# A change to a kernel

A Trainium2 kernel in raw Bass. Each change is traced through the code before it is run; then its result is given, and at the end why.

## The inputs

From the reference program:

~~~python
D_MODEL = 1024
BATCH = 1
SEQ = 2048
DEPTH = 1
MIX_WIDTH = D_MODEL
HGRN_WIDTH = D_MODEL // 2
HGRN_EXPAND = 128
HGRN_HEADS = HGRN_WIDTH // HGRN_EXPAND
HGRN_DV = HGRN_WIDTH // HGRN_HEADS
HGRN_CHUNK = 64
FOX_WIDTH = MIX_WIDTH - HGRN_WIDTH
FOX_HEAD_DIM = 64
FOX_HEADS = FOX_WIDTH // FOX_HEAD_DIM
Q_BLOCK = 128
D_FF = 4 * D_MODEL
NORM_EPS = 1e-6
SPLIT_SIZES = (HGRN_WIDTH, HGRN_WIDTH, HGRN_WIDTH, HGRN_WIDTH,
               FOX_WIDTH, FOX_WIDTH, FOX_WIDTH, FOX_HEADS)
IN_COLS = sum(SPLIT_SIZES)
SPLIT_POINTS = tuple(int(v) for v in np.cumsum(SPLIT_SIZES)[:-1])
kernel_name = "hymba_hgrn2_fox_hybrid"
_drawn_inputs = setup_inputs
def setup_inputs(seed: int = 0) -> dict:
    key = jax.random.key(seed)
    ks = jax.random.split(key, 12)
    f32 = jnp.float32
    x = jax.random.normal(ks[0], (BATCH, SEQ, D_MODEL), f32)
    lower_bounds = 0.1 * jax.random.normal(ks[1], (DEPTH, HGRN_WIDTH), f32)
    norm1_w = 1.0 + 0.02 * jax.random.normal(ks[2], (DEPTH, D_MODEL), f32)
    w_in = jax.random.normal(ks[3], (DEPTH, D_MODEL, IN_COLS), f32) * D_MODEL ** -0.5
    fox_f_bias = jax.random.uniform(ks[4], (DEPTH, FOX_HEADS), f32, minval=0.0, maxval=3.0)
    q_norm_w = 1.0 + 0.02 * jax.random.normal(ks[5], (DEPTH, FOX_HEAD_DIM), f32)
    k_norm_w = 1.0 + 0.02 * jax.random.normal(ks[6], (DEPTH, FOX_HEAD_DIM), f32)
    hgrn_norm_w = 1.0 + 0.02 * jax.random.normal(ks[7], (DEPTH, HGRN_DV), f32)
    w_out = jax.random.normal(ks[8], (DEPTH, MIX_WIDTH, D_MODEL), f32) * MIX_WIDTH ** -0.5
    norm2_w = 1.0 + 0.02 * jax.random.normal(ks[9], (DEPTH, D_MODEL), f32)
    w_up = jax.random.normal(ks[10], (DEPTH, D_MODEL, D_FF), f32) * D_MODEL ** -0.5
    w_down = jax.random.normal(ks[11], (DEPTH, D_FF, D_MODEL), f32) * D_FF ** -0.5
    return {"x": x, "lower_bounds": lower_bounds, "norm1_w": norm1_w, "w_in": w_in,
            "fox_f_bias": fox_f_bias, "q_norm_w": q_norm_w, "k_norm_w": k_norm_w,
            "hgrn_norm_w": hgrn_norm_w, "w_out": w_out, "norm2_w": norm2_w,
            "w_up": w_up, "w_down": w_down}
def setup_inputs(seed=0):
    import zlib
    import numpy as np
    out = dict(_drawn_inputs(seed))
    spreads = {}
    factors = {'q_norm_w': 8.0, 'k_norm_w': 8.0, 'hgrn_norm_w': 6.681, 'norm2_w': 3.372}
    for name, (base, spread) in spreads.items():
        noise = np.random.default_rng([zlib.crc32(name.encode()), seed]).standard_normal(out[name].shape)
        drawn = base * np.exp(spread * noise) if base else spread * noise
        out[name] = __import__('jax').numpy.asarray(drawn.astype(out[name].dtype))
    for name, factor in factors.items():
        out[name] = (out[name] * factor).astype(out[name].dtype)
    return out
~~~

## The kernel

This version passes the check below. Parts that the changes do not touch are left out, as marked.

~~~python
from contextlib import ExitStack
import concourse.bass as bass
from concourse import mybir
F32 = mybir.dt.float32
F32R = mybir.dt.float32r
ALU = mybir.AluOpType
ACT = mybir.ActivationFunctionType
AX = mybir.AxisListType
P = 128
BANK = 512
S = 2048
DM = 1024
DT = DM // P
TT = S // P
HH = 4
FH = 8
FD = 64
DFF = 4 * DM
EPS = 1e-6
NT = 5
V_, FQ_, FK_, FV_, G_ = range(NT)
# ... lines 22 to 31 left out
def place_under(nc, names, shapes):
    with ExitStack() as early:
        return [early.enter_context(nc.sbuf_tensor(name, shape, F32)) for name, shape in zip(names, shapes)]
def three_pass(nc, out, l_hi, l_lo, r_hi, r_lo, first, last):
    nc.tensor.matmul(out, l_hi, r_hi, start=first, stop=False)
    nc.tensor.matmul(out, l_hi, r_lo, start=False, stop=False)
    return nc.tensor.matmul(out, l_lo, r_hi, start=False, stop=last)
def constants(nc, ctx, inp):
    def sb(name, shape, dt=F32):
        return ctx.enter_context(nc.sbuf_tensor(name, shape, dt))
    c = {
        "ident": sb("ident", [P, P]),
        "neg_half": sb("neg_half", [P, FH]),
        "eps_dm": sb("eps_dm", [P, 1]),
        "eps_fd": sb("eps_fd", [P, FH]),
# ... lines 47 to 53 stand in the diff
    small_in = ctx.enter_context(nc.semaphore("small_in"))
    pool_step = ctx.enter_context(nc.semaphore("const_pool_step"))
    act_step = ctx.enter_context(nc.semaphore("const_act_step"))
    lb_step = ctx.enter_context(nc.semaphore("const_lb_step"))
    lb_work = sb("lb_work", [P, 3, HH])
    with nc.Block() as block:
        @block.sync
        def _(sp):
            with nc.allow_non_contiguous_dma(reason="512 values"):
                sp.dma_start(c["lb"][:], inp["lower_bounds"].rearrange("l (h p) -> p (l h)", p=P)).then_inc(small_in, 16)
            sp.dma_start(c["hgrn_w"][:], bcast(inp["hgrn_norm_w"], P)).then_inc(small_in, 16)
            sp.dma_start(c["qk_w"][:, 0, :], bcast(inp["q_norm_w"], FD)).then_inc(small_in, 16)
            sp.dma_start(c["qk_w"][:, 1, :], bcast(inp["k_norm_w"], FD)).then_inc(small_in, 16)
            sp.wait_ge(small_in, 64)
        @block.gpsimd
        def _(pool):
            nc.gpsimd.memset(c["neg_half"][:], -0.5)
            nc.gpsimd.memset(c["eps_dm"][:], DM * EPS)
            nc.gpsimd.memset(c["eps_fd"][:], FD * EPS)
            nc.gpsimd.memset(c["eps_p"][:], P * EPS)
            nc.gpsimd.memset(c["ident"][:], 0.0).then_inc(pool_step, 1)
            pool.wait_ge(pool_step, 1)
            nc.gpsimd.affine_select(out=c["ident"][:], in_=c["ident"][:], compare_op=ALU.not_equal, fill=1.0,
                                    base=0, pattern=[[-1, P]], channel_multiplier=1).then_inc(pool_step, 1)
            pool.wait_ge(pool_step, 2)
        @block.vector
        def _(dve):
            dve.wait_ge(small_in, 64)
            nc.vector.tensor_tensor(lb_work[:, 0, :], c["lb"][:], c["lb"][:], ALU.subtract).then_inc(lb_step, 1)
            nc.vector.tensor_scalar(c["qk_w"][:, 0, :], c["qk_w"][:, 0, :], -1.0, None, ALU.mult)
            nc.vector.tensor_scalar(c["qk_w"][:, 1, :], c["qk_w"][:, 1, :], float(FD) ** 0.5, None, ALU.mult)
            nc.vector.tensor_scalar(c["hgrn_w"][:], c["hgrn_w"][:], float(P) ** 0.5, None, ALU.mult)
            dve.wait_ge(act_step, 1)
            nc.vector.reciprocal(lb_work[:, 2, :], lb_work[:, 1, :]).then_inc(lb_step, 1)
            dve.wait_ge(lb_step, 2)
            nc.vector.tensor_tensor(lb_work[:, 0, :], lb_work[:, 1, :], lb_work[:, 2, :], ALU.mult).then_inc(lb_step, 1)
            dve.wait_ge(lb_step, 3)
            nc.vector.tensor_tensor(c["lb"][:], lb_work[:, 0, :], lb_work[:, 0, :], ALU.subtract).then_inc(lb_step, 1)
            dve.wait_ge(lb_step, 4)
            nc.vector.tensor_scalar(c["one_minus_lb"][:], c["lb"][:], -1.0, 1.0, ALU.mult, ALU.add).then_inc(lb_step, 1)
            dve.wait_ge(lb_step, 5)
        @block.scalar
        def _(act):
            act.wait_ge(lb_step, 1)
            nc.scalar.activation(lb_work[:, 1, :], lb_work[:, 0, :], ACT.Exp).then_inc(act_step, 1)
            act.wait_ge(act_step, 1)
# ... lines 100 to 106 stand in the diff
    COLS = [1024, 2048, 2560, 3072, 1536, 0, 512]
    FF = 3584
    raw_ring, x_ring = Ring(NRAW), Ring(2)
    def sem(name):
        return ctx.enter_context(nc.semaphore("p_" + name))
    x_in = [sem(f"x_in{k}") for k in range(2)]
    raw_in = [sem(f"raw_in{k}") for k in range(NRAW)]
    stored = [sem(f"stored{k}") for k in range(4)]
# ... lines 115 to 120 stand in the diff
    with ExitStack() as own:
        def sb(name, shape, dt=F32):
            return own.enter_context(nc.sbuf_tensor("p_" + name, shape, dt))
        ht_hi, ht_lo = sb("ht_hi", [P, DT, S], F32R), sb("ht_lo", [P, DT, S], F32R)
        w_hi = sb("w_hi", [P, NW, BANK], F32R)
        _, first_raw = place_under(nc, ["p_w_lo_low", "p_first_raw"], [[P, DT, BANK]] * 2)
        w_lo = sb("w_lo", [P, NW, BANK], F32R)
        raw = sb("raw", [P, NRAW, BANK])
        stage = sb("stage", [P, 4, BANK])
        xt = sb("xt", [P, 2, DM])
# ... lines 131 to 141 stand in the diff
        def raw_piece(m):
            return first_raw[:, m, :] if m < DT else raw[:, m % NRAW, :]
        def each_group(eng, body):
            with eng.Fori(0, 2) as i:
# ... lines 146 to 153 left out
        def _(sp):
            def load_x(t, slot):
                sp.dma_start(xt[:, slot, :], x_tiles[t]).then_inc(x_in[slot], 16)
# ... lines 157 to 162 left out
            sp.dma_start(w1[:], bcast(inp["norm1_w"], DM)).then_inc(w1_in, 16)
            for k in range(DT // 2):
                sp.dma_start(first_raw[:, 2 * k:2 * k + 2, :],
                             w_in[:, 2 * k:2 * k + 2, COLS[0]:COLS[0] + BANK]).then_inc(first_in[k], 16)
# ... lines 167 to 172 stand in the diff
                def body(i, j, last):
                    if ch == 0 and not (last and j >= 1):
# ... lines 175 to 180 left out
                    if ch < NT:
                        dst = tok_out[ch, 4 * i + j]
                    else:
                        dst = ch_out[ch - NT, i, :, j * BANK:(j + 1) * BANK]
                    sp.dma_start(dst, stage[:, j, :]).then_inc(stored[j], 16)
                if ch + 1 < CH:
# ... lines 187 to 194 stand in the diff
            def tile_rstd(t, slot):
                pool.wait_ge(squared, 2 * t + 2)
                nc.gpsimd.tensor_tensor(rstd[:, slot:slot + 1], ss[:, slot, 0:1], ss[:, slot, 1:2],
                                        ALU.add).then_inc(rstd_step, 1)
                pool.wait_ge(rstd_step, 3 * t + 1)
                nc.gpsimd.tensor_tensor(rstd[:, slot:slot + 1], rstd[:, slot:slot + 1], c["eps_dm"][:],
                                        ALU.add).then_inc(rstd_step, 1)
# ... lines 202 to 230 left out
        def _(act):
# ... lines 232 to 237 left out
            def tile_hi(t, slot):
                act.wait_ge(tp_ready, t + 1)
                nc.scalar.copy(ht_hi[:, :, bass.ds(t * P, P)], tpv[:, slot]).then_inc(ht_hi_done, 1)
            def cut_hi(m):
# ... lines 242 to 245 left out
                if m >= NW:
                    ch, d = divmod(m - NW, DT)
                    if d == DT - 1:
                        act.wait_ge(acc_ready, 16 * (ch + 1))
# ... lines 250 to 255 stand in the diff
            square_tile(0, 1)
            for m in (2, 3):
# ... lines 258 to 262 left out
            nc.scalar.copy(ff_hi[:], ff_raw[:]).then_inc(ffw_hi_done, 1)
            for ch in range(CH):
                def body(i, j, last):
                    n = 16 * ch + 4 * i + j
                    if ch == 0:
                        if not (last and j == 3):
                            tile_hi(4 * i + j + 1, (j + 1) % 2)
                        if not (last and j >= 2):
# ... lines 271 to 276 stand in the diff
                        act.wait_ge(banks_free, 4 + n)
                        nc.scalar.activation(work[:], acc[:, j, :],
# ... lines 279 to 281 left out
        def _(dve):
            def scale_tile(t, slot):
                dve.wait_ge(rstd_step, 3 * t + 3)
                nc.vector.scalar_tensor_tensor(xt[:, slot, :], xt[:, slot, :], rstd[:, slot:slot + 1], w1[:],
                                               ALU.mult, ALU.mult).then_inc(scaled, 1)
            def tile_lo(t, slot):
                dve.wait_ge(ht_hi_done, t + 1)
                nc.vector.tensor_tensor(ht_lo[:, :, bass.ds(t * P, P)], tpv[:, slot],
                                        ht_hi[:, :, bass.ds(t * P, P)].bitcast(F32), ALU.subtract).then_inc(ht_lo_done, 1)
# ... lines 291 to 296 stand in the diff
            dve.wait_ge(w1_scaled, 1)
# ... lines 298 to 304 left out
            for ch in range(CH):
                def body(i, j, last):
                    n = 16 * ch + 4 * i + j
                    if ch == 0:
                        if not (last and j == 3):
# ... lines 310 to 315 stand in the diff
                        k = n - 16 * FQ_
                        dve.wait_ge(act_out, k + 1)
                        nc.vector.tensor_reduce(qss[:, j % 2, :], work[:].rearrange("p (h e) -> p h e", h=FH),
# ... lines 319 to 326 stand in the diff
                        nc.vector.tensor_tensor(heads, src.rearrange("p (h e) -> p h e", h=FH),
                                                c["qk_w"][:, ch - FQ_:ch - FQ_ + 1, :].broadcast_to([P, FH, FD]),
                                                ALU.mult).then_inc(dve_step, 1)
                        dve.wait_ge(dve_step, k + 1)
                        dve.wait_ge(qk_rstd, 2 * k + 2)
                        nc.vector.tensor_tensor(heads, heads, qrs[:, j % 2, :].unsqueeze(2).broadcast_to([P, FH, FD]),
                                                ALU.mult).then_inc(banks_free, 1)
                    elif ch == G_:
                        k = n - 32
                        dve.wait_ge(act_out, 32 + n - 16 * G_ + 1)
                        nc.vector.tensor_tensor(dst, src, work[:], ALU.mult).then_inc(dve_step, 1)
                        dve.wait_ge(dve_step, 32 + n - 16 * G_ + 1)
# ... lines 339 to 350 left out
        def _(pe):
            def transpose_tile(t, slot):
                pe.wait_ge(scaled, t + 1)
                for d in range(DT):
                    last = nc.tensor.transpose(tpv[:, slot, d, :], xt[:, slot, d * P:(d + 1) * P], c["ident"][:])
                last.then_inc(tp_ready, 1)
            transpose_tile(0, 0)
            def token_major(ch, first):
                for t in range(TT):
                    tok = slice(t * P, (t + 1) * P)
                    if first:
                        if t + 1 < TT:
                            pe.wait_ge(ht_lo_done, t)
# ... lines 364 to 374 stand in the diff
                            pe.wait_ge(w_lo_done, DT * ch + d + 1)
                        m = three_pass(nc, acc[:, t % 4, :], ht_hi[:, d, tok], ht_lo[:, d, tok], w_hi[:, s, :],
                                       w_lo[:, s, :], d == 0, d == DT - 1)
# ... lines 378 to 383 stand in the diff
                    with pe.Fori(0, 4) as g:
                        pe.wait_ge(banks_free, 16 * ch + 4 * k + g + 1)
                        for d in range(DT):
# ... lines 387 to 389 left out
                            tok = bass.ds(g * BANK, BANK)
                            m = three_pass(nc, acc[:, g, :], w_hi[:, s, col], w_lo[:, s, col], ht_hi[:, d, tok],
# ... lines 392 to 401 stand in the diff
UN = BANK // P
def recurrence(nc, ctx, c, tok_in, ch_in, mix_out):
    def sem(name):
        return ctx.enter_context(nc.semaphore("r_" + name))
    q_in, f_in, v_in, g_in = ([sem(f"{n}_in{k}") for k in range(4)] for n in "qfvg")
    stored = [sem(f"stored{k}") for k in range(2)]
    (zeroed, blank_done, mask_step, masks_done, k_done, lnf_done, b_done, eb_done, d_done, e_done, ql_done, kl_done, a_ready, pm_done,
     kdt_ready, kdt_done, kdv_ready, s_done, o_ready, osq_done, orstd, fin) = (sem(n) for n in (
         "zeroed", "blank_done", "mask_step", "masks_done", "k_done", "lnf_done", "b_done", "eb_done", "d_done", "e_done", "ql_done",
         "kl_done", "a_ready", "pm_done", "kdt_ready", "kdt_done", "kdv_ready", "s_done", "o_ready",
         "osq_done", "orstd", "fin"))
    with ExitStack() as own:
        def sb(name, shape, dt=F32):
            return own.enter_context(nc.sbuf_tensor("r_" + name, shape, dt))
        def ps(name, shape):
            return own.enter_context(nc.psum_tensor("r_" + name, shape, F32))
# ... lines 418 to 431 left out
        mix = sb("mix", [P, 2, UN, P])
# ... lines 433 to 435 left out
        block = own.enter_context(nc.Block())
# ... lines 437 to 465 left out
        def _(sp):
            def load(h, u):
                sp.dma_start(q[:, u, :], ch_in[0, h, :, u * BANK:(u + 1) * BANK]).then_inc(q_in[u], 16)
                sp.dma_start(f[:, u, :], ch_in[1, h, :, u * BANK:(u + 1) * BANK]).then_inc(f_in[u], 16)
                for dst, group, done in ((v, V_, v_in), (g, G_, g_in)):
                    src = tok_in[group, u * UN:(u + 1) * UN, :, bass.ds(h * P, P)].rearrange("t p e -> p t e")
                    sp.dma_start(dst[:, u], src).then_inc(done[u], 16)
            def prologue():
                for u in range(3):
                    load(0, u)
            def unit(h, u):
                sp.wait_ge(fin, 16 * h + 4 * u + 4)
                dst = mix_out[u * UN:(u + 1) * UN, :, bass.ds(h * P, P)].rearrange("t p e -> p t e")
                sp.dma_start(dst, mix[:, u % 2]).then_inc(stored[u % 2], 16)
                if not (isinstance(h, int) and u > 0):
                    load(*nxt(h, u, 3))
            each_head(sp, prologue, unit, lambda h: None)
            for n in range(2):
                sp.wait_ge(stored[n], 16 * 2 * HH)
# ... lines 485 to 505 left out
                nc.gpsimd.tensor_copy(mask[:, LV, :], c["ident"][:]).then_inc(mask_step, 1)
# ... lines 507 to 727 left out
QG = KB // 4
SW = 2 * BANK
FAR = 2.0 ** 100
# ... lines 731 to 733 left out
    def next(self):
        return Head(self.n + 1, 1 - self.slot, self.half + self.slot)
# ... lines 736 to 742 left out
S_RING, T_RING, LAG = 3, 4, 3
S_ITEMS = sum(len(tile_parts(i)) for i in range(KB))
T_ITEMS = sum(4 * g + 4 for g in range(QG))
PREP = 3 * QG
RING = T_ITEMS + PREP + QG
assert RING % T_RING == 0 and S_ITEMS % S_RING == 0
def head_order(first=False, last=False, tail=False):
# ... lines 750 to 755 left out
        before = [(1, tg - 1, kb) for kb in range(4 * tg)] if g == 0 else blocks_of((g - 2) % QG)
# ... lines 757 to 760 left out
        for k, block in enumerate(blocks):
# ... lines 762 to 788 left out
        order += delayed
# ... lines 790 to 802 stand in the diff
    stored = [sem(f"stored{n}") for n in range(2)]
    with ExitStack() as own:
        def sb(name, shape, dt=F32):
            return own.enter_context(nc.sbuf_tensor("a_" + name, shape, dt))
        def ps(name, shape):
            return own.enter_context(nc.psum_tensor("a_" + name, shape, F32))
        kst, q1, q2 = (sb(n, [P, 2, S], F32R) for n in ("kst", "q1", "q2"))
        vcat = sb("vcat", [P, 2, KB, P], F32R)
        cb = sb("cb", [P, 2, S])
        qraw, kraw, vraw = (sb(n, [P, KB, FD]) for n in ("qraw", "kraw", "vraw"))
        kcat, qcat1, qcat2 = (sb(n, [P, KB, 2, FD], F32R) for n in ("kcat", "qcat1", "qcat2"))
        p = sb("p", [P, 2, 4, S])
        pt_hi, pt_lo = sb("pt_hi", [P, 4, BANK], F32R), sb("pt_lo", [P, 4, BANK], F32R)
        ot = sb("ot", [P, BANK])
        stage = sb("stage", [P, 2, KB, FD])
        low = sb("low", [P, KB, 6])
# ... lines 819 to 835 stand in the diff
            eng.wait_ge(counter, count)
            ops.tensor_tensor(lo, raw[:], hi.bitcast(F32), ALU.subtract).then_inc(done, 1)
        def cut_k(eng, ops, counter, count):
            cut_pair(eng, ops, kraw, kcat[:, :, 0, :], kcat[:, :, 1, :], counter, count, k_cut)
        def cut_q(eng, ops, counter, count):
            ops.tensor_copy(qcat1[:, :, 1, :], qraw[:]).then_inc(q_cut, 1)
            cut_pair(eng, ops, qraw, qcat1[:, :, 0, :], qcat2[:, :, 0, :], counter, count, q_cut)
            ops.tensor_tensor(qcat2[:, :, 1, :], qraw[:], qcat1[:, :, 0, :].bitcast(F32), ALU.subtract).then_inc(q_cut, 1)
        def cut_v(eng, ops, h, counter, count):
            cut_pair(eng, ops, vraw, vcat[:, h.slot, :, 0:FD], vcat[:, h.slot, :, FD:P], counter, count, v_cut)
# ... lines 846 to 848 left out
        def unit_out(act, h, u, slot, ring):
            act.wait_ge(t_ready, ring + 1)
            nc.scalar.copy(unit_places(h, u)[1], t_ps[slot][:]).then_inc(u_out, 1)
        def unit_in(pe, h, u, slot):
            cat, _, tiles = unit_places(h, u)
            if u == 0:
                pe.wait_ge(k_cut, h.n + 1)
            elif u == QG:
                pe.wait_ge(q_cut, 3 * (h.n + 1))
            for k, t in enumerate(tiles):
                m = nc.tensor.matmul(t_ps[slot][:, k * P:(k + 1) * P], cat[:, t].rearrange("p two e -> p (two e)"), ident_r[:],
# ... lines 860 to 950 stand in the diff
                after = order is TAIL
# ... lines 952 to 954 left out
                self.fold = 0 if first else QG * h.n - 2
                self.prep = PREP * h.n + (0 if after else PREP)
                self.ring = self.block + self.prep + self.fold
                self.slot = (0 if first else -KB - 2) + (0 if after else PREP)
                self.recent = (["prep"] * T_RING if first else ring_kinds(before))[-T_RING:]
# ... lines 960 to 979 left out
        def _(sp):
            def run(h, order, at):
                if order is FIRST or order is MIDDLE:
                    if order is MIDDLE:
                        wait_alone(sp, v_cut, h.n + 1, passed_sp)
                        load(sp, h.next())
                        wait_alone(sp, scored, at.score, passed_sp)
                    load_gate(sp, h.next())
                if order is not FIRST:
                    b = h.last()
# ... lines 990 to 995 stand in the diff
        @block.gpsimd
        def _(pool):
# ... lines 998 to 1004 stand in the diff
                    wait_alone(pool, q_in, 16 * (m.n + 1), passed_pool)
                    cut_q(pool, nc.gpsimd, hi_done, counts[1])
                    wait_alone(pool, v_in, 16 * (m.n + 1), passed_pool)
# ... lines 1008 to 1013 stand in the diff
            def run(h, order, at):
                ring = blocks = products = 0
                for item in order:
                    kind, slot = item[0], (at.slot + ring) % T_RING
                    if kind == "step" and order is not FIRST:
                        act.wait_ge(fin, QG * h.n + item[1] - QG + 1)
                    elif kind == "exp":
                        i = item[1]
                        n = len(tile_parts(i)) - 1
                        act.wait_ge(scored, at.score + last_item(i))
                        row = p[:, i // 4 % 2, i % 4, 0:(i + 1) * P]
                        nc.scalar.activation(row, row, ACT.Exp, scale=-1.0, bias=low[:, i, n:n + 1],
                                             accum_out=total[:, i // 4, i % 4:i % 4 + 1]).then_inc(p_ready, 1)
# ... lines 1027 to 1029 left out
                    elif kind == "block":
                        _, _, g, kb = item
# ... lines 1032 to 1039 left out
                    elif kind == "copy":
                        act.wait_ge(pv_done, at.product + products)
                        act.wait_ge(t_ready, at.ring + ring)
# ... lines 1043 to 1048 stand in the diff
            def run(h, order, at):
                ring = blocks = folds = s = 0
                for item in order:
                    kind, slot = item[0], (at.slot + ring) % T_RING
# ... lines 1053 to 1056 left out
                    elif kind == "score":
                        _, i, part = item
# ... lines 1059 to 1071 left out
                    elif kind == "block":
                        _, _, g, kb = item
                        j0 = queries(g, kb)
                        dve.wait_ge(t_hi, at.block + blocks + 1)
                        nc.vector.tensor_tensor(pt_lo[:, blocks % 4, j0:], t_ps[slot][:, j0:],
                                                pt_hi[:, blocks % 4, j0:].bitcast(F32), ALU.subtract).then_inc(t_lo, 1)
                        ring, blocks = ring + 1, blocks + 1
                    elif kind == "fold":
                        _, before, g = item
                        o = owner(h, before)
                        dve.wait_ge(p_ready, KB * o.n + 4 * g + 4)
                        nc.vector.reciprocal(recip[:, g, :], total[:, g, :]).then_inc(recip_done, 1)
                        dve.wait_ge(recip_done, at.fold + folds + 1)
                        dve.wait_ge(t_ready, at.ring + ring + 1)
                        if g == 0:
                            dve.wait_ge(stored[o.slot], 16 * o.half)
                        nc.vector.tensor_tensor(stage[:, o.slot, 4 * g:4 * g + 4, :],
# ... lines 1089 to 1094 stand in the diff
            bank_read = {"block": t_lo, "prep": u_out, "fold": fin}
            def run(h, order, at):
                s = products = folds = blocks = 0
                units = list(at.recent)
                for item in order:
                    kind, slot = item[0], (at.slot + len(units)) % T_RING
                    if kind in bank_read:
                        old = units[-T_RING]
                        count = units[T_RING:].count(old) - units[-T_RING:].count(old) + 1
                        pe.wait_ge(bank_read[old], {"block": at.block, "prep": at.prep, "fold": at.fold}[old] + count)
                        units.append(kind)
                    if kind == "score":
                        _, i, part = item
# ... lines 1108 to 1121 left out
                    elif kind == "block":
                        _, before, g, kb = item
# ... lines 1124 to 1126 left out
                            m = nc.tensor.transpose(t_ps[slot][:, j * P:(j + 1) * P], p[:, g % 2, j, kb * P:(kb + 1) * P], c["ident"][:])
                        m.then_inc(t_ready, 1)
                        blocks += 1
                    elif kind == "product":
                        _, before, g, kb = item
# ... lines 1132 to 1143 left out
                    elif kind == "fold":
                        _, before, g = item
                        pe.wait_ge(o_copied, QG * owner(h, before).n + g + 1)
                        for j in range(4):
# ... lines 1148 to 1153 stand in the diff
FT = BANK // P
CW = DM // BANK
def mix_and_mlp(nc, ctx, c, inp, mix_in, out):
    NRAW = 4
    PIECES = FC * 16
# ... lines 1159 to 1161 left out
    def sem(name):
        return ctx.enter_context(nc.semaphore("m_" + name))
# ... lines 1164 to 1173 left out
    with ExitStack() as own:
        def sb(name, shape, dt=F32):
            return own.enter_context(nc.sbuf_tensor("m_" + name, shape, dt))
        ht_hi = sb("ht_hi", [P, DT, HT * P], F32R)
        out_raw, = place_under(nc, ["m_out_raw"], [[P, DT, DM]])
        ht_lo = sb("ht_lo", [P, DT, HT * P], F32R)
# ... lines 1180 to 1199 left out
        block = own.enter_context(nc.Block())
# ... lines 1201 to 1430 left out
        def _(pe):
            def turn(src, dst):
                for d in range(DT):
                    m = nc.tensor.transpose(dst[:, d, :], src[:, d * P:(d + 1) * P], c["ident"][:])
# ... lines 1435 to 1445 left out
            for half in range(2):
# ... lines 1447 to 1465 left out
                def chunk(f, last):
                    first = isinstance(f, int) and f == 0
                    for k in range(8):
# ... lines 1469 to 1478 left out
                        tok, hid = slice(k // 4 * BANK, (k // 4 + 1) * BANK), slice(k % 4 * P, k % 4 * P + P)
# ... lines 1480 to 1485 left out
                    for t in range(HT):
                        tok = slice(t * P, (t + 1) * P)
                        for k in range(CW):
# ... lines 1489 to 1492 left out
                            for i in range(FT):
# ... lines 1494 to 1496 left out
                                m = three_pass(nc, down_ps[:, (2 * t + k) % 4, :], u_hi[:, i, tok], u_lo[:, i, tok],
# ... lines 1498 to 1500 left out
def build(nc, inp, out):
    with ExitStack() as ctx:
        c = constants(nc, ctx, inp)
        tok = nc.dram_tensor("tok_major", (NT, TT, P, BANK), F32, kind="Internal").ap()
# ... lines 1505 to 1513 stand in the diff
def kernel(**inputs):
# ... lines 1515 to 1527 left out
~~~

## The check

Each version is built for the chip and then run in the instruction-level simulator with its race detector on. The run must end, and the outputs must be finite and agree with the reference within bounds. A version can fail by a data race, a semaphore race, a deadlock, NaN or inf, wrong values, a read of memory that it has not written, or a refusal by the build. The simulator fills memory that was never written with NaN and refuses most reads of bytes that still belong to an earlier tile.

## Change 1, to the kernel above

~~~diff
--- before.py
+++ after.py
@@ -47,7 +47,6 @@
         "eps_p": sb("eps_p", [P, 1]),
         "lb": sb("lb", [P, HH]),
         "one_minus_lb": sb("one_minus_lb", [P, HH]),
-        "ff_logit": sb("ff_logit", [P, TT, FH]),
         "hgrn_w": sb("hgrn_w", [P, P]),
         "qk_w": sb("qk_w", [P, 2, FD]),
     }
@@ -100,7 +99,7 @@
     return c
 def bcast(row, n):
     return bass.AP(tensor=row.tensor, offset=row.offset, ap=[[0, P], [1, n]])
-def project(nc, ctx, c, inp, tok_out, ch_out):
+def project(nc, ctx, c, inp, tok_out, ch_out, cum_out):
     NW = 16
     NRAW = 2
     CH = 7
@@ -115,6 +114,7 @@
     first_in = [sem(f"first_in{k}") for k in range(DT // 2)]
     w1_in, ff_in, squared, rstd_step, scaled, tp_ready = (sem(n) for n in ("w1_in", "ff_in", "squared", "rstd_step", "scaled", "tp_ready"))
     ht_hi_done, ht_lo_done, w_hi_done, w_lo_done, w_used = (sem(n) for n in ("ht_hi", "ht_lo", "w_hi", "w_lo", "w_used"))
+    bias_in, ff_ready, gate_act, gate_dve, cum_stored = (sem(n) for n in ("bias_in", "ff_ready", "gate_act", "gate_dve", "cum_stored"))
     ffw_hi_done, ffw_lo_done, w1_scaled = sem("ffw_hi"), sem("ffw_lo"), sem("w1_scaled")
     acc_ready, banks_free, act_out, summed, qk_rstd, dve_step = (
         sem(n) for n in ("acc_ready", "banks_free", "act_out", "summed", "qk_rstd", "dve_step"))
@@ -131,11 +131,14 @@
         w1 = sb("w1", [P, DM])
         work = sb("work", [P, BANK])
         ff_raw, ff_hi, ff_lo = sb("ff_raw", [P, DT, FH]), sb("ff_hi", [P, DT, FH], F32R), sb("ff_lo", [P, DT, FH], F32R)
+        f_bias, one = sb("f_bias", [FH, 1]), sb("one", [FH, 1])
+        gate = xt[0:FH].rearrange("h a b -> h (a b)")
         ss, rstd = sb("ss", [P, 2, 2]), sb("rstd", [P, 2])
         qss, qrs = sb("qss", [P, 2, FH]), sb("qrs", [P, 2, FH])
         acc = own.enter_context(nc.psum_tensor("p_acc", [P, 4, BANK], F32))
         tp = own.enter_context(nc.psum_tensor("p_tp", [P, 4, BANK], F32))
         tpv = tp[:].rearrange("p (u b) (d t) -> p u (b d) t", u=2, t=P)
+        gate_ps = tp[0:FH].rearrange("h a b -> h (a b)")
         x_tiles = inp["x"].rearrange("b (t p) d -> (b t) p d", p=P)
         w_in = inp["w_in"].rearrange("l (d p) n -> p (l d) n", p=P)
         block = own.enter_context(nc.Block())
@@ -167,6 +170,8 @@
                 if k == 0:
                     load_x(1, 1)
             sp.dma_start(ff_raw[:], w_in[:, :, FF:FF + FH]).then_inc(ff_in, 16)
+            with nc.allow_non_contiguous_dma(reason="8 values"):
+                sp.dma_start(f_bias[:], inp["fox_f_bias"].rearrange("l h -> h l")).then_inc(bias_in, 16)
             sp.wait_ge(tp_ready, 1)
             load_x(2, 0)
             for ch in range(CH):
@@ -187,8 +192,12 @@
                     for m in range(NRAW):
                         load_piece(8 * (ch + 1) + m)
                 each_group(sp, body)
+                if ch == NT:
+                    sp.wait_ge(gate_dve, 5)
+                    sp.dma_start(cum_out, gate).then_inc(cum_stored, 16)
             for j in range(4):
                 sp.wait_ge(stored[j], 16 * 4 * CH)
+            sp.wait_ge(cum_stored, 16)
         @block.gpsimd
         def _(pool):
             steps = [0]
@@ -250,6 +259,13 @@
                     else:
                         act.wait_ge(w_used, (DT - 1) * ch + d + 1)
                 nc.scalar.copy(w_hi[:, m % NW, :], raw_piece(m)).then_inc(w_hi_done, 1)
+            def log_sigmoid():
+                act.wait_ge(gate_dve, 1)
+                nc.scalar.activation(gate_ps, gate, ACT.Abs).then_inc(gate_act, 1)
+                act.wait_ge(gate_act, 1)
+                nc.scalar.activation(gate_ps, gate_ps, ACT.Exp, scale=-1.0).then_inc(gate_act, 1)
+                act.wait_ge(gate_act, 2)
+                nc.scalar.activation(gate_ps, gate_ps, ACT.Ln, bias=1.0).then_inc(gate_act, 1)
             square_tile(0, 0)
             for m in (0, 1):
                 cut_hi(m)
@@ -271,6 +287,8 @@
                             square_tile(i + (j + 2) // 4, (j + 2) % 4)
                     for m in piece_beside(ch, i, j):
                         cut_hi(m)
+                    if ch == NT and isinstance(i, int) and i == 2 and j == 0:
+                        log_sigmoid()
                     k = {FQ_: 0, FK_: 1, G_: 2, CH - 1: 3}.get(ch)
                     if k is not None:
                         act.wait_ge(acc_ready, n + 1)
@@ -291,6 +309,18 @@
             def cut_lo(m):
                 dve.wait_ge(w_hi_done, m + 1)
                 nc.vector.tensor_tensor(w_lo[:, m, :], raw_piece(m), w_hi[:, m, :].bitcast(F32), ALU.subtract).then_inc(w_lo_done, 1)
+            def gate_logits():
+                dve.wait_ge(bias_in, 16)
+                dve.wait_ge(ff_ready, 1)
+                nc.vector.tensor_scalar(gate, gate_ps, f_bias[:, 0:1], None, ALU.add).then_inc(gate_dve, 1)
+            def gate_sums():
+                dve.wait_ge(gate_act, 3)
+                nc.vector.tensor_scalar(gate, gate, 0.0, None, ALU.min).then_inc(gate_dve, 1)
+                dve.wait_ge(gate_dve, 2)
+                nc.vector.tensor_tensor(gate, gate, gate_ps, ALU.subtract).then_inc(gate_dve, 1)
+                nc.vector.memset(one[:], 1.0).then_inc(gate_dve, 1)
+                dve.wait_ge(gate_dve, 4)
+                nc.vector.tensor_tensor_scan(gate, one[:, 0:1].broadcast_to([FH, S]), gate, 0.0, ALU.mult, ALU.add).then_inc(gate_dve, 1)
             dve.sem_inc(banks_free, 4)
             dve.wait_ge(w1_in, 16)
             nc.vector.tensor_scalar(w1[:], w1[:], float(DM) ** 0.5, None, ALU.mult).then_inc(w1_scaled, 1)
@@ -310,6 +340,10 @@
                             tile_lo(4 * i + j + 1, (j + 1) % 2)
                         if not (last and j >= 2):
                             scale_tile(4 * i + j + 2, j % 2)
+                    if ch == NT and isinstance(i, int) and i == 2 and j == 0:
+                        gate_logits()
+                    if ch == NT and isinstance(i, int) and i == 3 and j == 0:
+                        gate_sums()
                     dve.wait_ge(acc_ready, n + 1)
                     src, dst = acc[:, j, :], stage[:, j, :]
                     if ch in (FQ_, FK_):
@@ -319,8 +353,6 @@
                                                 AX.X, ALU.add).then_inc(summed, 1)
                     dve.wait_ge(stored[j], 16 * (4 * ch + i))
                     if ch in (V_, FV_):
-                        if ch == FV_:
-                            nc.vector.tensor_copy(c["ff_logit"][:, 4 * i + j, :], tp[:, j, 0:FH])
                         nc.vector.tensor_copy(dst, src).then_inc(banks_free, 1)
                     elif ch in (FQ_, FK_):
                         heads = dst.rearrange("p (h e) -> p h e", h=FH)
@@ -364,11 +396,6 @@
                             transpose_tile(t + 1, (t + 1) % 2)
                         pe.wait_ge(ht_lo_done, t + 1)
                     pe.wait_ge(banks_free, 16 * ch + t + 1)
-                    if isinstance(ch, int) and ch == FV_:
-                        pe.wait_ge(ffw_lo_done, 1)
-                        for d in range(DT):
-                            three_pass(nc, tp[:, t % 4, 0:FH], ht_hi[:, d, tok], ht_lo[:, d, tok], ff_hi[:, d, :],
-                                       ff_lo[:, d, :], d == 0, d == DT - 1)
                     for d in range(DT):
                         s = DT * (ch % 2) + d
                         if t == 0:
@@ -378,6 +405,14 @@
                         if t == TT - 1 and d < DT - 1:
                             m.then_inc(w_used, 1)
                     m.then_inc(acc_ready, 1)
+            def forget_logits():
+                pe.wait_ge(ffw_lo_done, 1)
+                for g in range(4):
+                    tok = slice(g * BANK, (g + 1) * BANK)
+                    for d in range(DT):
+                        m = three_pass(nc, tp[0:FH, g, :], ff_hi[:, d, :], ff_lo[:, d, :], ht_hi[:, d, tok], ht_lo[:, d, tok],
+                                       d == 0, d == DT - 1)
+                m.then_inc(ff_ready, 1)
             def channel_major(ch):
                 for k in range(4):
                     col = slice(k * P, (k + 1) * P)
@@ -392,10 +427,9 @@
                                            ht_lo[:, d, tok], d == 0, d == DT - 1)
                         m.then_inc(acc_ready, 1)
             token_major(0, True)
-            with pe.Fori(1, FV_) as ch:
+            with pe.Fori(1, NT) as ch:
                 token_major(ch, False)
-            token_major(FV_, False)
-            token_major(G_, False)
+            forget_logits()
             channel_major(NT)
             channel_major(NT + 1)
 LV = 7
@@ -790,13 +824,13 @@
     return order
 def ring_kinds(order):
     return [item[0] for item in order if item[0] in ("block", "prep", "fold")]
-def attention(nc, ctx, c, inp, tok_in, cum_dram, mix_out):
+def attention(nc, ctx, c, tok_in, cum_in, mix_out):
     def sem(name):
         return ctx.enter_context(nc.semaphore("a_" + name))
-    names = ("bias_in", "gate_dve", "gate_act", "gate_pe", "gate_pool", "cum_stored", "consts_done", "q_in", "k_in", "v_in",
+    names = ("mask_step", "consts_done", "q_in", "k_in", "v_in",
              "s_ready", "scored", "p_ready", "t_ready", "t_hi", "t_lo", "u_out", "hi_done", "k_cut", "q_cut", "v_cut",
              "pv_done", "o_copied", "fin", "recip_done")
-    (bias_in, gate_dve, gate_act, gate_pe, gate_pool, cum_stored, consts_done, q_in, k_in, v_in, s_ready, scored, p_ready,
+    (mask_step, consts_done, q_in, k_in, v_in, s_ready, scored, p_ready,
      t_ready, t_hi, t_lo, u_out, hi_done, k_cut, q_cut, v_cut, pv_done, o_copied, fin, recip_done) = (sem(n) for n in names)
     passed_dve, passed_pool, passed_sp = sem("passed_dve"), sem("passed_pool"), sem("passed_sp")
     cb_in = [sem(f"cb_in{n}") for n in range(2)]
@@ -819,17 +853,14 @@
         total, recip = sb("total", [P, QG, 4]), sb("recip", [P, QG, 4])
         ident_r, beyond_r, beyond = sb("ident_r", [P, P], F32R), sb("beyond_r", [P, P], F32R), sb("beyond", [P, P])
         fold = sb("fold", [P, FD])
-        bias = sb("bias", [P, FH])
-        gx, gy, gz, prefix, gi = sb("gx", [P, P]), sb("gy", [P, P]), sb("gz", [P, P]), sb("prefix", [P, P]), sb("gi", [P, P], mybir.dt.int32)
         s_ps = [ps(f"s{n}", [P, BANK]) for n in range(S_RING)]
         t_ps = [ps(f"t{n}", [P, BANK]) for n in range(T_RING)]
         o_ps = ps("o", [P, BANK])
-        own_block = own.enter_context(ExitStack())
         def load(sp, h):
             for dst, group, done in ((kraw, FK_, k_in), (qraw, FQ_, q_in), (vraw, FV_, v_in)):
                 sp.dma_start(dst[:], tok_in[group, :, :, bass.ds(h.n * FD, FD)].rearrange("t p e -> p t e")).then_inc(done, 16)
         def load_gate(sp, h):
-            row = cum_dram[bass.ds(h.n, 1), :].partition_broadcast(P)
+            row = cum_in[bass.ds(h.n, 1), :].partition_broadcast(P)
             sp.dma_start(cb[:, h.slot:h.slot + 1, :], row).then_inc(cb_in[h.slot], 16)
         def cut_pair(eng, ops, raw, hi, lo, counter, count, done):
             ops.tensor_copy(hi, raw[:]).then_inc(counter, 1)
@@ -860,91 +891,7 @@
                                      start=True, stop=True)
             m.then_inc(t_ready, 1)
         first_head = Head(0, 0, 0)
-        with nc.Block() as block:
-            @block.sync
-            def _(sp):
-                sp.dma_start(bias[:], bcast(inp["fox_f_bias"], FH)).then_inc(bias_in, 16)
-                load(sp, first_head)
-                sp.wait_ge(gate_dve, 8)
-                for t in range(TT):
-                    sp.dma_start(cum_dram[:, t * P:(t + 1) * P], gz[t * FH:(t + 1) * FH, :]).then_inc(cum_stored, 16)
-                sp.wait_ge(cum_stored, 16 * TT)
-                load_gate(sp, first_head)
-                sp.wait_ge(k_cut, 1)
-                sp.wait_ge(q_cut, 3)
-                sp.wait_ge(v_cut, 1)
-                load(sp, first_head.next())
-            @block.gpsimd
-            def _(pool):
-                nc.gpsimd.iota(gi[:], pattern=[[1, P]], base=0, channel_multiplier=-1).then_inc(gate_pool, 1)
-                nc.gpsimd.memset(beyond[:], 0.0).then_inc(gate_pool, 1)
-                pool.wait_ge(gate_pool, 2)
-                nc.gpsimd.affine_select(out=beyond[:], in_=beyond[:], compare_op=ALU.is_ge, fill=FAR, base=0,
-                                        pattern=[[-1, P]], channel_multiplier=1).then_inc(gate_pool, 1)
-                pool.wait_ge(consts_done, 3)
-                nc.gpsimd.affine_select(out=prefix[:], in_=prefix[:], compare_op=ALU.is_gt, fill=0.0, base=0,
-                                        pattern=[[1, P]], channel_multiplier=-1).then_inc(gate_pool, 1)
-                pool.wait_ge(gate_pool, 4)
-            @block.scalar
-            def _(act):
-                act.wait_ge(gate_dve, 1)
-                nc.scalar.activation(gy[:], gx[:], ACT.Abs).then_inc(gate_act, 1)
-                act.wait_ge(gate_act, 1)
-                nc.scalar.activation(gy[:], gy[:], ACT.Exp, scale=-1.0).then_inc(gate_act, 1)
-                act.wait_ge(gate_act, 2)
-                nc.scalar.activation(gy[:], gy[:], ACT.Ln, bias=1.0).then_inc(gate_act, 1)
-                act.wait_ge(gate_act, 3)
-                for u in range(PREP):
-                    unit_out(act, first_head, u, u % T_RING, u)
-                act.wait_ge(u_out, PREP)
-            @block.vector
-            def _(dve):
-                xv = gx[:].rearrange("p (t h) -> p t h", h=FH)
-                dve.wait_ge(bias_in, 16)
-                nc.vector.tensor_tensor(xv, c["ff_logit"][:], bias[:].unsqueeze(1).broadcast_to([P, TT, FH]),
-                                        ALU.add).then_inc(gate_dve, 1)
-                nc.vector.tensor_copy(ident_r[:], c["ident"][:]).then_inc(consts_done, 1)
-                nc.vector.tensor_tensor(fold[:], c["ident"][:, 0:FD], c["ident"][:, FD:P], ALU.add)
-                dve.wait_ge(gate_pool, 1)
-                nc.vector.tensor_scalar(gi[:], gi[:], FH - 1, None, ALU.bitwise_and).then_inc(consts_done, 1)
-                dve.wait_ge(consts_done, 2)
-                nc.vector.tensor_scalar(prefix[:], gi[:], 0.0, None, ALU.is_equal).then_inc(consts_done, 1)
-                dve.wait_ge(gate_pool, 3)
-                nc.vector.tensor_copy(beyond_r[:], beyond[:])
-                dve.wait_ge(k_in, 16)
-                cut_k(dve, nc.vector, consts_done, 4)
-                dve.wait_ge(gate_act, 3)
-                nc.vector.tensor_scalar(gx[:], gx[:], 0.0, None, ALU.min).then_inc(gate_dve, 1)
-                dve.wait_ge(gate_dve, 2)
-                nc.vector.tensor_tensor(gx[:], gx[:], gy[:], ALU.subtract).then_inc(gate_dve, 1)
-                nc.vector.memset(gz[:], 1.0).then_inc(gate_dve, 1)
-                dve.wait_ge(gate_pe, 1)
-                dve.wait_ge(gate_dve, 4)
-                nc.vector.tensor_tensor_scan(gy[:], gz[:], s_ps[0][:, 0:P], 0.0, ALU.mult, ALU.add).then_inc(gate_dve, 1)
-                dve.wait_ge(gate_pe, 2)
-                dve.wait_ge(gate_dve, 5)
-                nc.vector.tensor_copy(gx[:, 0:1], s_ps[1][:, 0:1]).then_inc(gate_dve, 1)
-                dve.wait_ge(gate_dve, 6)
-                nc.vector.tensor_scalar(gz[:], gy[:], gx[:, 0:1], None, ALU.add).then_inc(gate_dve, 2)
-                dve.wait_ge(q_in, 16)
-                cut_q(dve, nc.vector, consts_done, 5)
-                dve.wait_ge(v_in, 16)
-                cut_v(dve, nc.vector, first_head, consts_done, 6)
-                dve.wait_ge(gate_dve, 8)
-            @block.tensor
-            def _(pe):
-                pe.wait_ge(gate_dve, 3)
-                nc.tensor.transpose(s_ps[0][:, 0:P], gx[:], c["ident"][:]).then_inc(gate_pe, 1)
-                pe.wait_ge(consts_done, 3)
-                for u in range(T_RING):
-                    unit_in(pe, first_head, u, u)
-                pe.wait_ge(gate_dve, 5)
-                pe.wait_ge(gate_pool, 4)
-                nc.tensor.matmul(s_ps[1][:, 0:1], prefix[:], gy[:, P - 1:P], start=True, stop=True).then_inc(gate_pe, 1)
-                for u in range(T_RING, PREP):
-                    pe.wait_ge(u_out, u + 1 - T_RING)
-                    unit_in(pe, first_head, u, u % T_RING)
-        block = own_block.enter_context(nc.Block())
+        block = own.enter_context(nc.Block())
         class At:
             def __init__(self, h, order, before):
                 first = before is None
@@ -990,6 +937,10 @@
                     wait_alone(sp, fin, QG * h.n, passed_sp)
                     sp.dma_start(mix_out[:, :, bass.ds(b.n * FD + FH * FD, FD)].rearrange("t p e -> p t e"),
                                  stage[:, b.slot]).then_inc(stored[b.slot], 16)
+            load(sp, first_head)
+            load_gate(sp, first_head)
+            sp.wait_ge(v_cut, 1)
+            load(sp, first_head.next())
             each_head(sp, run)
             for n in range(2):
                 sp.wait_ge(stored[n], 16 * FH // 2)
@@ -998,7 +949,7 @@
             def run(h, order, at):
                 if order is FIRST or order is MIDDLE:
                     m = h.next()
-                    counts = [3 * h.n + 1, 3 * h.n + 2, 3 * h.n + 3]
+                    counts = [3 * m.n + 1, 3 * m.n + 2, 3 * m.n + 3]
                     wait_alone(pool, t_ready, at.ring, passed_pool)
                     wait_alone(pool, k_in, 16 * (m.n + 1), passed_pool)
                     cut_k(pool, nc.gpsimd, hi_done, counts[0])
@@ -1008,6 +959,11 @@
                     if order is MIDDLE:
                         wait_alone(pool, pv_done, T_ITEMS * h.n, passed_pool)
                     cut_v(pool, nc.gpsimd, m, hi_done, counts[2])
+            nc.gpsimd.memset(beyond[:], 0.0).then_inc(mask_step, 1)
+            pool.wait_ge(mask_step, 1)
+            nc.gpsimd.affine_select(out=beyond[:], in_=beyond[:], compare_op=ALU.is_ge, fill=FAR, base=0,
+                                    pattern=[[-1, P]], channel_multiplier=1).then_inc(mask_step, 1)
+            pool.wait_ge(v_cut, 1)
             each_head(pool, run)
         @block.scalar
         def _(act):
@@ -1043,6 +999,8 @@
                         nc.scalar.copy(ot[:], o_ps[:]).then_inc(o_copied, 1)
                     elif kind == "fold":
                         ring += 1
+            for u in range(PREP):
+                unit_out(act, first_head, u, u % T_RING, u)
             each_head(act, run)
         @block.vector
         def _(dve):
@@ -1089,6 +1047,16 @@
                                                 t_ps[slot][:, 0:4 * FD].rearrange("p (j e) -> p j e", e=FD),
                                                 recip[:, g, :].unsqueeze(2).broadcast_to([P, 4, FD]), ALU.mult).then_inc(fin, 1)
                         ring, folds = ring + 1, folds + 1
+            nc.vector.tensor_copy(ident_r[:], c["ident"][:]).then_inc(consts_done, 1)
+            dve.wait_ge(k_in, 16)
+            cut_k(dve, nc.vector, hi_done, 1)
+            dve.wait_ge(q_in, 16)
+            cut_q(dve, nc.vector, hi_done, 2)
+            dve.wait_ge(mask_step, 2)
+            nc.vector.tensor_copy(beyond_r[:], beyond[:]).then_inc(consts_done, 1)
+            nc.vector.tensor_tensor(fold[:], c["ident"][:, 0:FD], c["ident"][:, FD:P], ALU.add).then_inc(consts_done, 1)
+            dve.wait_ge(v_in, 16)
+            cut_v(dve, nc.vector, first_head, hi_done, 3)
             each_head(dve, run)
         @block.tensor
         def _(pe):
@@ -1148,6 +1116,12 @@
                             m = nc.tensor.matmul(t_ps[slot][:, j * FD:(j + 1) * FD], ot[:, j * P:(j + 1) * P], fold[:],
                                                  start=True, stop=True)
                         m.then_inc(t_ready, 1)
+            pe.wait_ge(consts_done, 1)
+            for u in range(PREP):
+                if u >= T_RING:
+                    pe.wait_ge(u_out, u + 1 - T_RING)
+                unit_in(pe, first_head, u, u % T_RING)
+            pe.wait_ge(consts_done, 3)
             each_head(pe, run)
 HT = TT // 2
 FC = DFF // BANK
@@ -1505,9 +1479,9 @@
         chan = nc.dram_tensor("chan_major", (2, HH, P, S), F32, kind="Internal").ap()
         cum = nc.dram_tensor("cum_gates", (FH, S), F32, kind="Internal").ap()
         mix = nc.dram_tensor("mixed", (TT, P, DM), F32, kind="Internal").ap()
-        project(nc, ctx, c, inp, tok, chan)
+        project(nc, ctx, c, inp, tok, chan, cum)
         recurrence(nc, ctx, c, tok, chan, mix)
-        attention(nc, ctx, c, inp, tok, cum, mix)
+        attention(nc, ctx, c, tok, cum, mix)
         mix_and_mlp(nc, ctx, c, inp, mix, out)
 _INS = ["x", "lower_bounds", "norm1_w", "w_in", "fox_f_bias", "q_norm_w", "k_norm_w", "hgrn_norm_w", "w_out",
         "norm2_w", "w_up", "w_down"]
~~~

### Trace

1. Hunks in order.
   - constants: `ff_logit` leaves the dictionary.
   - project: `cum_out` argument; semaphores `bias_in`, `ff_ready`, `gate_act`, `gate_dve`, `cum_stored`; tiles `f_bias`, `one`; views `gate` (xt, partitions 0-7) and `gate_ps` (tp, partitions 0-7).
   - project sync: bias load, store of `gate`, wait on `cum_stored`.
   - project ACT/DVE: `log_sigmoid`, `gate_logits`, `gate_sums` at ch 5; the `ff_logit` copy leaves.
   - project PE: per-tile logits leave, `forget_logits` arrives, the loop becomes `pe.Fori(1, NT)`.
   - attention: the gate semaphores and tiles and the whole first block leave; `mask_step` arrives; the remaining prologues move into the main block; `hi_done` is renumbered.
   - build: argument lists.

2. Shapes and space. xt is [128, 2, 1024], so `gate` is [8, 2048]. tp is [128, 4, 512], so `gate_ps` is [8, 2048] over four banks. `f_bias` and `one` are tiny, and the 512 bytes per partition of `ff_logit` go. Semaphores: project gains 5; attention loses 6 and gains 1.

3. `forget_logits`. Operands: stationary `ff_hi[:, d, :]` [128, 8], moving `ht_hi[:, d, tok]` [128, 512], output `tp[0:FH, g, :]`, one full bank. Argument order matches `three_pass(nc, out, l_hi, l_lo, r_hi, r_lo, ...)`. Each g opens its own bank with start at d == 0, so no group clears another's written bits. Are tp's earlier readers finished? In channel 0, PE waits `ht_lo_done` up to 16; DVE's `tile_lo` waits `ht_hi_done`, so both the ACT and the DVE read of every transposed tile are behind PE. ff_lo comes through `ffw_lo_done`. Closed.

4. Loop `pe.Fori(1, NT)` runs ch = 1..4. The one remaining printed special case was `isinstance(ch, int) and ch == FV_`, now removed. Index `DT * (ch % 2) + d` at ch = 3 gives 8..15, at ch = 4 gives 0..7. Wait counts such as `16 * ch + t + 1` are linear. Closed for the printed lines.

5. Reuse of xt. Can a late reader of x meet `gate_logits`? DVE waits `ff_ready`, carried by PE's last logit matmul, which is behind all PE transposes of xt. Squares precede `rstd_step`, which precedes `scaled`, which precedes those transposes; the x loads precede the squares. No printed line uses xt after channel 0. Closed.

6. Gate chain. DVE add: `gate_dve` 1, after `bias_in` 16. ACT waits 1: Abs reads gate and writes gate_ps (`gate_act` 1); Exp waits 1 (2); Ln waits 2 (3). DVE waits 3: min (`gate_dve` 2), wait 2, subtract (3), memset of `one` (4), wait 4, scan (5). SP waits 5, then stores. Every read-after-write has its wait, the same-engine ones included, as the Trainium skill's Vector page requires. The subtract has one PSUM tensor input, which the PSUM page permits. The 4-byte outputs in PSUM from ACT are legal. During this PE writes only acc, in other banks. Values: min(x,0) - ln(1+exp(-|x|)), then a running sum with state*1 + x, in (head, token) layout, what the old transposed path stored. One 2048-long fp32 scan replaces 16 scans plus offsets; rounding grows a little at magnitudes around 1000, but nearby differences, which decide the softmax, stay near 1e-4.

7. Could the gate chain deadlock? DVE at ch 5, i 2 needs `ff_ready`, which PE gives before any ch 5 matmul. ACT at (5, 2, 0) does its cuts first, then waits `gate_dve` 1, which DVE gives at the same step without a wait on ACT's later work there. DVE's wait for `gate_act` 3 is at i 3. SP waits `gate_dve` 5 only after issuing all ch 5 stores and loads, so DVE is not starved. The body that makes i an integer 2 and 3 is left out; `eng.Fori(0, 2)` covers i = 0 and 1 and four groups exist, so 2 and 3 follow it outside. No cycle in the printed lines.

8. Cum in DRAM. SP waits `cum_stored` 16 before project's block ends; attention's `load_gate` comes two phases later. The cb readers' `cb_in` wait is in lines left out; the removed block did not wait for `cb_in` either, so that wait has to be in the main run.

9. Attention prologue, raw tiles. SP loads head 0, then waits only `v_cut` 1 before overwriting kraw and qraw. Are the k and q cuts finished? DVE issues cut_k, cut_q, cut_v in order, and the Trainium skill's PSUM page calls VectorE's queue strict FIFO. Issue order alone would not be completion, but cut_v's second instruction waits `hi_done` 3, carried by an instruction behind them in that FIFO datapath, which holds each op until the pipe has emptied. Closed.

10. `hi_done`. DVE uses 1, 2, 3 for head 0; pool uses `3 * m.n + 1`, so 4, 5, 6 for head 1. Can pool increment early? Pool waits `v_cut` 1, given after DVE's wait for 3. No. `k_in` reaches 32 only after `v_cut` 1, past DVE's wait for 16. `q_cut` 3 is waited by PE at unit 4; pool's next cuts wait `t_ready` 12, later than that. Closed.

11. Constants. ident_r gives `consts_done` 1, beyond_r 2, fold 3. beyond_r waits `mask_step` 2 from pool's affine_select, which waits for its memset. PE waits 1 before the preps, 3 before the heads. Pool posts both mask steps before waiting for `v_cut`, so there is no cycle.

12. t_ps in the prologue: unit 4 waits `u_out` 1, unit 11 waits 8. On entering FIRST, `at.prep` is 12 and recent is four "prep", so the first ring item waits 12 + (0 - 4 + 1) = 9, then 10, 11, 12. Correct for slots 0..3.

13. What else did the removed barrier order? First, vcat of head 0: DVE cuts it before any score work, and products need `t_lo` from that queue, so it is covered. Second, kst, q1 and q2 of head 0: ACT writes them in `unit_out`, and PE's first score reads them. The prologue leaves PE having waited only `u_out` 8, whereas the last four units need up to 12. The wait in the "score" branch is left out. Later heads need the same ACT-to-PE ordering inside the main block without any barrier, so a wait on `u_out` for a head's preps is the natural form there; if ordering came only from bank reuse, head 0 would race. This cannot be closed from print.

14. Weighing. All printed counts, operands and orders agree. The riskiest access is PE's first read of q2 for head 0 after ACT's last prologue copies; its closing line is not printed, but the same need in every later head makes it likely to exist. If it fails, it would be as a data race. The forecast is a pass.

Verdict before the run: it passes the check (chance of passing: 75 in 100).

### Result

The version passed the check.

## Why change 1 passed

A near version failed with a data race:

~~~text
RaceCondition: Single-core race (core 0)
READ(a_kcat) without proper synchronization with prior op WRITE(a_kcat) which is Pool instruction #464, but this READ is only synchronized with Pool instructions through #463.
Prior Instruction I-7804 :  PL TensorCopy out=[dt.float32r@a_kcat_set:[[2048, 128], [128, 16], [1, 64]]] in=[dt.float32@a_kraw_set:[[1024, 128], [1, 1024]]]  update:S[a_hi_done]++1
Current Instruction I-7806 :  PL TensorTensor wait:S[a_hi_done]>=1 out=[dt.float32r@a_kcat_set+64:[[2048, 128], [128, 16], [1, 64]]] in=[dt.float32@a_kraw_set:[[1024, 128], [1, 1024]], dt.float32@a_kcat_set:[[2048, 128], [128, 16], [1, 64]]] op=AluOpType.subtract  update:S[a_k_cut]++1
~~~

From that version to this one:

~~~diff
--- before.py
+++ after.py
@@ -950,5 +950,5 @@
                 if order is FIRST or order is MIDDLE:
                     m = h.next()
-                    counts = [3 * h.n + 1, 3 * h.n + 2, 3 * h.n + 3]
+                    counts = [3 * m.n + 1, 3 * m.n + 2, 3 * m.n + 3]
                     wait_alone(pool, t_ready, at.ring, passed_pool)
                     wait_alone(pool, k_in, 16 * (m.n + 1), passed_pool)
~~~

The easiest place to break is `hi_done`. In the old kernel DVE cut head 0 on `consts_done`, so `hi_done` belonged to Pool, and `3 * h.n + 1` was right for the next head's cuts. The change has DVE cut head 0 with `cut_k(dve, nc.vector, hi_done, 1)` and the calls with 2 and 3, so three increments exist before Pool begins its cuts. The line that keeps it right is `counts = [3 * m.n + 1, 3 * m.n + 2, 3 * m.n + 3]`, giving 4, 5, 6 for head 1.

The near version kept `h.n`. At head 0 Pool's `TensorTensor` then has `wait:S[a_hi_done]>=1`, already met by DVE, so nothing orders it after Pool's own `TensorCopy` I-7804, whose `a_kcat` bytes I-7806 reads. The message says so: synchronised only through Pool instruction #463, while the write is #464. With `m.n` the wait is 4, reachable only through that copy, since DVE makes only three increments; `pool.wait_ge(v_cut, 1)` holds Pool until DVE has passed its own wait for 3.

The deciding rule: a Pool read of an earlier Pool write needs a wait that cannot be met before that write completes, or an explicit drain.

On a chip. No chip run of this version is shown, and a pass in the simulator leaves that open.

The trace in hindsight. The forecast was right. Step 10 decided it: it counted 1, 2, 3 for DVE and 4, 5, 6 for Pool, and closed early increments through `v_cut`. It did not spell out that `cut_pair` on Pool depends on those numbers, and step 14 ranked the first read of `q2` as riskier.

Step 9 is false in "holds each op until the pipe has emptied": the Vector page says a next op that is not held starts earlier. The clean run supports the ordering itself.

Steps 7, 8 and 13 rested on left-out lines; the result settles the doubt in 13 and the `cb_in` wait for the simulator. The 1e-4 figure in step 6 was a guess; the values pass.

To carry over. When a second engine starts incrementing a counter that an existing engine waits on by absolute value, recount every wait, and check that each threshold is reachable only through the write it guards.
